# A change to a kernel

A Trainium2 kernel in Tile. Each change is traced through the code before it is run; then its result is given, and at the end why.

## The inputs

From the reference program:

~~~python
D_MODEL = 2048
BATCH = 1
SEQ = 512
DEPTH = 1
EPS = 1e-6
D_MIX = 2 * D_MODEL
CONV_K = 4
CHUNK = 128
SSD_WIDTH = D_MIX // 2
SSD_HEAD_DIM = 64
SSD_HEADS = SSD_WIDTH // SSD_HEAD_DIM
SSD_GROUPS = 8
SSD_STATE = 128
SSD_XBC = SSD_WIDTH + 2 * SSD_GROUPS * SSD_STATE
LRU_WIDTH = D_MIX // 4
LRU_BLOCKS = 16
LRU_BLOCK = LRU_WIDTH // LRU_BLOCKS
LRU_C = 8.0
MLSTM_WIDTH = D_MIX // 4
MLSTM_HEADS = 4
MLSTM_HEAD_DIM = MLSTM_WIDTH // MLSTM_HEADS
MLSTM_QKV_BLOCK = 4
MLSTM_NBLK = MLSTM_WIDTH // MLSTM_QKV_BLOCK
MLSTM_KSCALE = MLSTM_HEAD_DIM ** -0.5
D_FF = ((8 * D_MODEL + 3 * 256 - 1) // (3 * 256)) * 256
IN_SIZES = (SSD_WIDTH, SSD_XBC, SSD_HEADS, LRU_WIDTH, LRU_WIDTH, MLSTM_WIDTH, MLSTM_WIDTH)
D_IN = sum(IN_SIZES)
IN_SPLITS = [sum(IN_SIZES[:i + 1]) for i in range(len(IN_SIZES) - 1)]
kernel_name = "hymba_ssd_rglru_mlstm_hybrid"
_first_inputs = setup_inputs
_narrow_inputs = setup_inputs
~~~

The reference program's inputs, by name, type and shape:

~~~text
x: float32 [1, 512, 2048]
norm1_w: float32 [1, 2048]
w_in: float32 [1, 2048, 10272]
ssd_conv_w: float32 [1, 4, 4096]
ssd_conv_b: float32 [1, 4096]
ssd_dt_bias: float32 [1, 32]
ssd_a_log: float32 [1, 32]
ssd_d: float32 [1, 32]
ssd_norm_w: float32 [1, 2048]
lru_conv_w: float32 [1, 4, 1024]
lru_conv_b: float32 [1, 1024]
lru_w_a: float32 [1, 16, 64, 64]
lru_b_a: float32 [1, 1024]
lru_w_x: float32 [1, 16, 64, 64]
lru_b_x: float32 [1, 1024]
lru_lambda: float32 [1, 1024]
ml_conv_w: float32 [1, 4, 1024]
ml_conv_b: float32 [1, 1024]
ml_w_q: float32 [1, 256, 4, 4]
ml_w_k: float32 [1, 256, 4, 4]
ml_w_v: float32 [1, 256, 4, 4]
ml_w_if: float32 [1, 3072, 8]
ml_b_if: float32 [1, 8]
ml_norm_w: float32 [1, 1024]
w_out: float32 [1, 4096, 2048]
norm2_w: float32 [1, 2048]
w_gate_up: float32 [1, 2048, 11264]
w_down: float32 [1, 5632, 2048]
norm_f_w: float32 [2048]
~~~

## The kernel

This version passes the check below. Parts that the changes do not touch are left out, as marked.

~~~python
from contextlib import ExitStack
import numpy as np
import concourse.bass as bass
import concourse.tile as tile
from concourse import mybir
F32 = mybir.dt.float32
F32R = mybir.dt.float32r
AF = mybir.ActivationFunctionType
ALU = mybir.AluOpType
PSUM = bass.MemoryType.PSUM
DRAM = bass.MemoryType.DRAM
P = 128
T = 512
NCH = 4
KD = 16
NF = 44
FB = 4
NB = NF // FB
NG = 8
EPS = 1e-6
BIG = 3.0e38
GELU_C = 0.7978845608028654
V_N1, V_N2, V_NF = 0, 16, 32
V_SCW, V_SCB = 48, 176
V_LCW, V_LCB = 208, 240
V_MCW, V_MCB = 248, 280
V_SN, V_D = 288, 304
V_BA, V_BX, V_LAM, V_MN = 320, 328, 336, 344
NV = 352
LRU_AT = (0, 0, 1, 2, 4, 6)
YA_EARLY = 16
def unit_order():
    o = []
    for g in range(NG):
        o += [("B", g), ("C", g), ("X", 2 * g), ("X", 2 * g + 1), ("Z", 2 * g), ("Z", 2 * g + 1)]
    lru = [[("LG", i), ("LX", i)] for i in range(8)]
    o += sum(lru[:LRU_AT[0]], []) + [("MX", i) for i in range(8)] + sum(lru[LRU_AT[0]:LRU_AT[1]], [])
    for h in range(4):
        o += [("MO", 2 * h), ("MO", 2 * h + 1)] + sum(lru[LRU_AT[1 + h]:LRU_AT[2 + h]], [])
    return o + sum(lru[LRU_AT[5]:], [])
FIRST = dict(Z=0, X=2048, B=4096, C=5120, LG=6176, LX=7200, MX=8224, MO=9248)
C_DT = 6144
UNITS = unit_order()
def trunk(tc, A, out):
    nc = tc.nc
    sync, act, dve, pool, pe = nc.sync, nc.scalar, nc.vector, nc.gpsimd, nc.tensor
    ctx = ExitStack()
    const = ctx.enter_context(tc.tile_pool(name="const", bufs=1))
    wpool = ctx.enter_context(tc.tile_pool(name="wpool", bufs=1))
    dram = ctx.enter_context(tc.tile_pool(name="dram", bufs=1, space=DRAM))
    ps_mm = ctx.enter_context(tc.tile_pool(name="ps_mm", bufs=3, space=PSUM))
    ps_sm = ctx.enter_context(tc.tile_pool(name="ps_sm", bufs=5, space=PSUM))
    def bank(name):
        return ps_sm.tile([P, T], F32, name=name, tag="sm")
    def tt(eng, o, a, b, op):
        eng.tensor_tensor(out=o, in0=a, in1=b, op=op)
    def stt(o, a, s, b, op0, op1):
        dve.scalar_tensor_tensor(out=o, in0=a, scalar=s, in1=b, op0=op0, op1=op1)
    def actf(o, a, f, **kw):
        act.activation(out=o, in_=a, func=f, **kw)
    vecs = const.tile([P, NV], F32, name="vecs")
    sync.dma_start(out=vecs, in_=A["vecs"])
    rows = const.tile([36, 4], F32, name="rows")
    cmat = const.tile([P, 2 * P + 36 + 32], F32, name="cmat")
    ident, negmask, sel, sel32 = cmat[:, 0:P], cmat[:, P:2 * P], cmat[:, 2 * P:2 * P + 36], cmat[:, 2 * P + 36:]
    ones = const.tile([P, P], F32, name="ones")
    pool.memset(ones, 1.0)
    one4 = const.tile([P, P], F32, name="one4")
# ... lines 69 to 71 left out
    eps = const.tile([P, 1], F32, name="eps")
    pool.memset(eps, EPS)
    half = const.tile([P, NV], F32, name="half")
    def vc(i, n=1):
        return vecs[:, i:i + n]
    def hv(i, n=1):
        return half[:, i:i + n]
    loaded = {}
    def load(src, h, ahead=False):
        early = isinstance(src, int)
        if early and not ahead and (src, h) in loaded:
            return loaded.pop((src, h))
        r = wpool.tile([P, 8 * P], F32, name="raw", tag="raw", bufs=3)
        s = A["w_in"][src] if early else src
        sync.dma_start(out=r, in_=s[:, h * 8 * P:(h + 1) * 8 * P])
        if ahead:
            loaded[src, h] = r
        return r
    def weights(src):
        parts = []
        for h in range(2):
            r = load(src, h)
            hi = wpool.tile([P, 8 * P], F32R, name="whi", tag="whi", bufs=3)
            lo = wpool.tile([P, 8 * P], F32R, name="wlo", tag="wlo", bufs=3)
            actf(hi, r, AF.Copy)
            tt(dve, lo, r, hi.bitcast(F32), ALU.subtract)
            parts.append((hi, lo))
        return [tuple(x[:, k % 8 * P:(k % 8 + 1) * P] for x in parts[k // 8]) for k in range(16)]
    def product(ps, w, xs, cols=slice(0, T)):
        n = len(w)
        for k in range(n):
            (wh, wl), (xh, xl) = w[k], xs[k]
            pe.matmul(ps, lhsT=wh, rhs=xh[:, cols], start=k == 0, stop=False)
            pe.matmul(ps, lhsT=wh, rhs=xl[:, cols], start=False, stop=False)
            pe.matmul(ps, lhsT=wl, rhs=xh[:, cols], start=False, stop=k == n - 1)
    def unit(src, xs):
        ps = ps_mm.tile([P, T], F32, name="mm", tag="mm")
        product(ps, weights(src), xs)
        return ps
    def split_scaled(pl, x, w, tag):
        hi = pl.tile([P, T], F32R, name=tag + "h", tag=tag + "h")
        lo = pl.tile([P, T], F32R, name=tag + "l", tag=tag + "l")
        actf(hi, x, AF.Copy, scale=w)
        stt(lo, x, w, hi.bitcast(F32), ALU.mult, ALU.subtract)
        return hi, lo
    def split(pl, x, tag):
        hi = pl.tile([P, T], F32R, name=tag + "h", tag=tag + "h")
        lo = pl.tile([P, T], F32R, name=tag + "l", tag=tag + "l")
        actf(hi, x, AF.Copy)
        tt(dve, lo, x, hi.bitcast(F32), ALU.subtract)
        return hi, lo
    def mean_rsqrt(ps, n, pl, tag):
        r = pl.tile([P, n], F32, name=tag, tag=tag)
        actf(r, ps[:, 0:n], AF.Sqrt, scale=1.0 / (KD * P), bias=eps)
        dve.reciprocal(out=r, in_=r)
        return r
    def chunk_cumsum(o, x, n):
        for c in range(NCH):
            s = slice(c * P, (c + 1) * P)
            dve.tensor_tensor_scan(out=o[:, s], data0=ones[0:n, :], data1=x[:, s], initial=0.0,
                                   op0=ALU.mult, op1=ALU.add)
    def log1p_exp_neg(e, n, w, pl, **kw):
        r = pl.tile([n, w], F32, name="l1_r", **kw)
        p = pl.tile([n, w], F32, name="l1_p", **kw)
        r2 = pl.tile([n, w], F32, name="l1_r2", **kw)
        dve.tensor_scalar(out=p, in0=e, scalar1=2.0, scalar2=None, op0=ALU.add)
        dve.reciprocal(out=r, in_=p)
# ... lines 139 to 146 left out
    upool_cm = tc.tile_pool(name="upool", bufs=16, reuse_waits="tile")
    upool = upool_cm.__enter__()
    mix_cm = tc.tile_pool(name="mix", bufs=2, reuse_waits="tile")
    mix = mix_cm.__enter__()
    u = []
    with tc.tile_pool(name="start", bufs=1, side="right", reuse_waits="tile") as st:
        wdt = st.tile([P, KD, 32], F32, name="wdt")
# ... lines 154 to 156 left out
        for q in range(4):
            xq = st.tile([P, 4, T], F32, name=f"xq{q}")
# ... lines 159 to 169 left out
            for k in range(4 * q, 4 * q + 4):
                hi = upool.tile([P, T], F32R, name="uh", tag="uh")
                lo = upool.tile([P, T], F32R, name="ul", tag="ul")
                if k % 2:
                    pool.tensor_scalar(out=hi, in0=xq[:, k % 4], scalar1=vc(V_N1 + k), scalar2=None, op0=ALU.mult)
                else:
                    actf(hi, xq[:, k % 4], AF.Copy, scale=vc(V_N1 + k))
                stt(lo, xq[:, k % 4], vc(V_N1 + k), hi.bitcast(F32), ALU.mult, ALU.subtract)
                u.append((hi, lo))
            sq = st.tile([P, 4, T], F32, name="sqq", tag="sqq", bufs=2)
            actf(sq, xq, AF.Square)
            for j in range(4):
                pe.matmul(ps_q[32 * j:32 * j + 32, :], lhsT=ones[:, 0:32], rhs=sq[:, j], start=q == 0, stop=q == 3)
        part = st.tile([P, T], F32, name="part", tag="part", bufs=2)
        actf(part, ps_q, AF.Copy)
        ps = bank("ps_rs")
        pe.matmul(ps, lhsT=one4, rhs=part, start=True, stop=True)
        rsb = mean_rsqrt(ps, T, const, "rsb")
        part = st.tile([P, T], F32, name="part", tag="part", bufs=2)
        actf(part, ps_t, AF.Copy)
        ps_t = bank("ps_t2")
        pe.matmul(ps_t[0:32, :], lhsT=sel32, rhs=part, start=True, stop=True)
    dve.tensor_scalar(out=half, in0=vecs, scalar1=0.5, scalar2=None, op0=ALU.mult)
    index = {n: i for i, n in enumerate(UNITS)}
    def project(kind, i):
        return unit(index[kind, i], u)
    def conv(ps, w, b, tile_i, ntiles, silu, dst):
        cin, o = dst
# ... lines 198 to 200 left out
        a = mix.tile([P, T], F32, name="cacc", tag="cacc") if silu else o
# ... lines 202 to 204 left out
        if silu:
            t = mix.tile([P, T], F32, name="ct", tag="t0")
# ... lines 207 to 209 left out
    def new_cin():
        return mix.tile([P, T + 3], F32, name="cin", tag="cin")
    y_dram = [dram.tile([P, T], F32, name=f"y{i}") for i in range(32)]
    stat_d = dram.tile([NG, T], F32, name="stat_d")
    with tc.tile_pool(name="ssd", bufs=2, side="right", reuse_waits="tile") as sp:
        dx = sp.tile([32, T], F32, name="dx", tag="csb", bufs=7)
        dl = sp.tile([32, T], F32, name="dl", tag="csb", bufs=7)
# ... lines 217 to 222 left out
        an = const.tile([32, 1], F32, name="an")
# ... lines 224 to 226 left out
        cs = sp.tile([32, T], F32, name="cs", tag="csb", bufs=7)
        chunk_cumsum(cs, dx, 32)
        cend = const.tile([32, NCH], F32, name="cend")
        dve.tensor_copy(cend, cs[:, P - 1::P])
        cs_d = dram.tile([32, T], F32, name="cs_d")
        cend_d = dram.tile([32, NCH], F32, name="cend_d")
        sync.dma_start(out=cs_d, in_=cs)
        sync.dma_start(out=cend_d, in_=cend)
        ps = bank("ps_tok")
        for i, src in enumerate((dl, cs)):
# ... lines 237 to 239 left out
        tok = sp.tile([P, 2, NCH, 32], F32, name="tok", bufs=1)
        dve.tensor_copy(tok.rearrange("p a c h -> p (a c h)"), ps[:, 0:256])
        dt_tok, cs_tok = tok[:, 0], tok[:, 1]
        cend_b = sp.tile([P, 32, NCH], F32, name="cend_b", bufs=1)
        sync.dma_start(out=cend_b.rearrange("p h c -> p (h c)"),
                       in_=cend_d.rearrange("h c -> (h c)").unsqueeze(0).to_broadcast([P, 32 * NCH]))
        wtok = sp.tile([P, NCH, 32], F32, name="wtok", bufs=1)
# ... lines 247 to 249 left out
        dec = sp.tile([P, NCH, 32], F32, name="dec", bufs=1)
        actf(dec, cend_b.rearrange("p h c -> p c h"), AF.Exp)
        for g in range(NG):
            bT = conv(project("B", g), V_SCW, V_SCB, 16 + g, 32, True, (new_cin(), sp.tile([P, T], F32, name="bT")))
            cT = conv(project("C", g), V_SCW, V_SCB, 24 + g, 32, True, (new_cin(), sp.tile([P, T], F32, name="cT")))
            xsT = [conv(project("X", 2 * g + j), V_SCW, V_SCB, 2 * g + j, 32, True,
                        (new_cin(), sp.tile([P, T], F32, name="xsT", tag="xsT", bufs=3))) for j in range(2)]
            zs = []
            for j in range(2):
                ps = project("Z", 2 * g + j)
                zh = mix.tile([P, T], F32, name="zh", tag="cacc")
                tt(dve, zh, ps, rsb, ALU.mult)
                z = sp.tile([P, T], F32, name="zs", tag="zs", bufs=3)
# ... lines 263 to 268 left out
            btok = sp.tile([P, NCH, P], F32, name="btok", bufs=1)
# ... lines 270 to 274 left out
            sc = sp.tile([P, T], F32, name="sc", bufs=1)
            actf(sc, ps_s, AF.Copy)
            gsum = None
            for j in range(2):
# ... lines 279 to 282 left out
                xd = sp.tile([P, NCH, P], F32, name="xd")
                xw = sp.tile([P, NCH - 1, P], F32, name="xw")
# ... lines 285 to 292 left out
                hs = sp.tile([P, NCH - 1, P], F32, name="hs", bufs=1)
# ... lines 294 to 299 left out
                ecs = sp.tile([P, T], F32, name="ecs")
                ps_d = bank("ps_d")
                es = []
                for i in range(2):
                    h = h0 + i
                    e = sp.tile([P, T], F32, name="csb", tag="csb", bufs=7)
# ... lines 306 to 322 left out
                y = sp.tile([P, T], F32, name="y")
# ... lines 324 to 328 left out
                sq = sp.tile([P, T], F32, name="gsq")
# ... lines 330 to 338 left out
            gs = sp.tile([P, P], F32, name="gs", bufs=1)
            actf(gs, ps[:, 0:P], AF.Copy)
            sync.dma_start(out=stat_d[g].rearrange("(c t) -> c t", c=NCH), in_=gs[0:P:32, :])
        gst = const.tile([P, 32], F32, name="gst")
        sync.dma_start(out=gst, in_=stat_d.rearrange("g (a b) -> (g a) b", b=32))
        actf(gst, gst, AF.Sqrt, scale=1.0 / 256, bias=eps)
        dve.reciprocal(out=gst, in_=gst)
        grs_d = dram.tile([NG, T], F32, name="grs_d")
        sync.dma_start(out=grs_d.rearrange("g (a b) -> (g a) b", b=32), in_=gst)
    sp2 = const.tile([P, 2, 8], F32, name="sp2")
    se = const.tile([P, 8], F32, name="se")
# ... lines 350 to 356 left out
    def lru(i):
        ps = project("LG", i)
        ge = mix.tile([P, T], F32, name="ge")
        gv = mix.tile([P, T], F32, name="gv", tag="cacc")
        tt(dve, ge, ps, rsb, ALU.mult)
        actf(gv, ge, AF.Square)
        dve.tensor_scalar(out=gv, in0=gv, scalar1=0.044715, scalar2=1.0, op0=ALU.mult, op1=ALU.add)
        tt(pool, gv, gv, ge, ALU.mult)
        actf(gv, gv, AF.Tanh, scale=GELU_C)
        stt(ge, gv, 1.0, ge, ALU.add, ALU.mult)
        xc = mix.tile([P, T], F32, name="xc", bufs=1)
        conv(project("LX", i), V_LCW, V_LCB, i, 8, False, (new_cin(), xc))
        lbd = mix.tile([P, 2, P], F32, name="lbd", bufs=1)
        sync.dma_start(out=lbd.rearrange("p a b -> p (a b)"), in_=A["lru_bd"][i])
        tr = mix.tile([P, T], F32, name="tr", bufs=1)
        ti = mix.tile([P, T], F32, name="ti", bufs=1)
        for k, (o, b) in enumerate(((tr, V_BA), (ti, V_BX))):
            ps = bank("ps_l")
            pe.matmul(ps, lhsT=lbd[:, k, :], rhs=xc, start=True, stop=True)
            actf(o, ps, AF.Sigmoid, bias=vc(b + i))
        tt(dve, xc, xc, ti, ALU.mult)
        th, q = ti, tr
        a = mix.tile([P, T], F32, name="la", tag="t0")
        m = mix.tile([P, T], F32, name="lm", tag="cacc")
        actf(a, tr, AF.Exp, scale=sp2[:, 1, i:i + 1])
        actf(th, tr, AF.Tanh, scale=sp2[:, 0, i:i + 1])
        actf(q, a, AF.Identity, bias=ones[:, 0:1])
        tt(dve, m, th, q, ALU.mult)
        stt(m, a, -1.0, m, ALU.add, ALU.add)
        tt(dve, m, m, q, ALU.mult)
        stt(a, m, -0.5, a, ALU.mult, ALU.add)
        actf(th, th, AF.Sqrt)
        stt(q, a, 1.0, th, ALU.add, ALU.mult)
        tt(pool, xc, xc, q, ALU.mult)
        hh = mix.tile([P, T], F32, name="hh", tag="cacc")
        dve.tensor_tensor_scan(out=hh, data0=a, data1=xc, initial=0.0, op0=ALU.mult, op1=ALU.add)
        stt(ge, hh, 0.5, ge, ALU.mult, ALU.mult)
        sync.dma_start(out=y_dram[16 + i], in_=ge)
    for i in range(LRU_AT[0]):
        lru(i)
    with tc.tile_pool(name="ml", bufs=1, side="right", reuse_waits="tile") as mp:
        mx, mc = [], []
        for i in range(8):
            cin = mp.tile([P, T + 3], F32, name=f"mx{i}")
            o = mp.tile([P, T], F32, name=f"mc{i}")
# ... lines 402 to 406 left out
        wif = mp.tile([P, 3, 8, 4, 8], F32, name="wif", tag="va")
        sync.dma_start(out=wif.rearrange("p a b c d -> p (a b c d)"), in_=A["w_if"])
        w4 = mp.tile([P, 5, 8, 4], F32, name="w4")
# ... lines 410 to 413 left out
        weff = mp.tile([P, 2, 8, 32], F32, name="weff", tag="tot")
# ... lines 415 to 418 left out
        ps = bank("ps_ga")
# ... lines 420 to 424 left out
        gsum = mp.tile([P, T], F32, name="gsum", tag="w", bufs=9)
        actf(gsum, ps, AF.Copy)
        ps = bank("ps_gs")
        pe.matmul(ps[0:36, :], lhsT=sel, rhs=gsum, start=True, stop=True)
        def row(n):
            return mp.tile([4, T], F32, name=n, tag="w", bufs=9)
        ig, lf, t1 = row("ig"), row("lf"), row("t1")
# ... lines 432 to 439 left out
        G = [row(n) for n in ("a_r", "si_r", "em_r", "pw_r")]
        a_r, si_r, em_r, pw_r = G
        tt(dve, a_r, ig, bc, ALU.subtract)
        R = lp
        m = mp.tile([4, NCH], F32, name="m")
# ... lines 445 to 455 left out
        actf(si_r, si_r, AF.Exp, scale=-1.0)
        actf(em_r, em_r, AF.Exp, scale=-1.0)
        actf(pw_r, pw_r, AF.Exp)
        R_d = dram.tile([4, T], F32, name="R_d")
        sync.dma_start(out=R_d, in_=R)
        so = mp.tile([4, NCH], F32, name="so")
        dve.tensor_copy(so, si_r[:, P - 1::P])
        so_d = dram.tile([4, NCH], F32, name="so_d")
        sync.dma_start(out=so_d, in_=so)
        sold = mp.tile([P, 4 * NCH], F32, name="sold")
        sync.dma_start(out=sold, in_=so_d.rearrange("h c -> (h c)").unsqueeze(0).to_broadcast([P, 4 * NCH]))
        ps = bank("ps_gt")
# ... lines 468 to 471 left out
        gt = mp.tile([P, 4, NCH, 4], F32, name="gt")
        dve.tensor_copy(gt.rearrange("p k c h -> p (k c h)"), ps[:, 0:64])
        for h in range(4):
            gates = []
            for e in range(2):
                og = mp.tile([P, T], F32, name="og", tag="og", bufs=2)
# ... lines 478 to 481 left out
            bdv = mp.tile([P, 2, P], F32, name="bdv")
            sync.dma_start(out=bdv.rearrange("p a b -> p (a b)"), in_=A["ml_bdv"][h])
            Rb = mp.tile([P, T], F32, name="Rb", tag="w", bufs=9)
            sync.dma_start(out=Rb, in_=R_d[h:h + 1, :].to_broadcast([P, T]))
            qT, kT, kt = [], [], []
            for e in range(2):
                i = 2 * h + e
                q = mp.tile([P, T], F32, name="qT", tag="w", bufs=9)
                k = mp.tile([P, T], F32, name="kT", tag="w", bufs=9)
                for j in range(4):
                    mcj = mc[i]
                    if j:
                        mcj = mp.tile([P, T], F32, name="mcj", tag="mcj", bufs=3)
# ... lines 495 to 506 left out
                kk = mp.tile([P, NCH - 1, P], F32, name="kt", tag="w", bufs=9)
# ... lines 508 to 511 left out
            va = mp.tile([P, NCH, 258], F32, name="va")
# ... lines 513 to 532 left out
            tot = mp.tile([P, NCH, 258], F32, name="tot")
            st = None
            for c in range(NCH):
# ... lines 536 to 546 left out
                if c < NCH - 1:
                    vw = mp.tile([P, 258], F32, name="vw", tag="vw", bufs=1)
                    pool.tensor_scalar(out=vw, in0=va[:, c, :], scalar1=gt[:, 3, c, h:h + 1], scalar2=None, op0=ALU.mult)
                    new = []
                    for e in range(2):
                        ps = bank("ps_c")
                        pe.matmul(ps[:, 0:258], lhsT=kt[e][:, c, :], rhs=vw, start=True, stop=True)
                        cn = mp.tile([P, 258], F32, name="cn", tag="cn", bufs=4)
# ... lines 555 to 561 left out
            d1 = mp.tile([P, NCH], F32, name="d1", tag="d1", bufs=2)
            stt(d1, den, -1.0, den, ALU.mult, ALU.max)
            tt(dve, d1, d1, gt[:, 2, :, h], ALU.max)
            ri = mp.tile([P, NCH], F32, name="ri", tag="ri", bufs=2)
            dve.reciprocal(out=ri, in_=d1)
            mv = mp.tile([P, NCH, 2], F32, name="mv", tag="mv", bufs=2)
            for c in range(NCH):
                bst = mp.tile([P, 6], F32, name="bst", tag="bst", bufs=2)
                dve.bn_stats(out=bst, in_=tot[:, c, 0:256])
                dve.bn_aggr(out=mv[:, c, :], in_=bst)
            sd = mp.tile([P, NCH], F32, name="sd", tag="sd", bufs=2)
# ... lines 573 to 580 left out
            for e in range(2):
                i = 2 * h + e
                og = gates[e]
                ps = bank("ps_ht")
                for c in range(NCH):
                    pe.transpose(out=ps[:, c * P:(c + 1) * P], in_=tot[:, c, e * P:(e + 1) * P], identity=ident)
                stt(og, ps, hv(V_MN + i), og, ALU.mult, ALU.mult)
                sync.dma_start(out=y_dram[24 + i], in_=og)
            for i in range(LRU_AT[1 + h], LRU_AT[2 + h]):
                lru(i)
    h_d = [dram.tile([P, T], F32, name=f"h{i}") for i in range(KD)]
    vpool_cm = tc.tile_pool(name="vpool", bufs=16, side="right", reuse_waits="tile")
    vpool = vpool_cm.__enter__()
    ya = []
    def ssd_half(k):
        if k % 2 == 0:
            gb.append(vpool.tile([P, T], F32, name="gb", bufs=2))
            sync.dma_start(out=gb[-1], in_=grs_d[k // 2:k // 2 + 1, :].to_broadcast([P, T]))
        yt = vpool.tile([P, T], F32, name="yt", bufs=3)
        sync.dma_start(out=yt, in_=y_dram[k])
        stt(yt, yt, hv(V_SN + k), gb[-1], ALU.mult, ALU.mult)
        ya.append(split(vpool, yt, "v"))
    gb = []
    for k in range(YA_EARLY):
        ssd_half(k)
    for i in range(LRU_AT[5], 8):
        lru(i)
    mix_cm.__exit__(None, None, None)
    for k in range(YA_EARLY, KD):
        ssd_half(k)
    with tc.tile_pool(name="wo", bufs=2, reuse_waits="tile") as wo:
        for m in range(KD):
            xt = vpool.tile([P, T], F32, name="hx", tag="yt", bufs=3)
            sync.dma_start(out=xt, in_=A["xT"][m // 4, :, m % 4 * T:(m % 4 + 1) * T])
            ps = unit(A["w_out"][0, m], ya)
            tt(dve, xt, ps, xt, ALU.add)
            sync.dma_start(out=h_d[m], in_=xt)
        yb = []
        for k in range(KD):
            yt = wo.tile([P, T], F32, name="yt")
            sync.dma_start(out=yt, in_=y_dram[16 + k])
            yb.append(split(upool, yt, "u"))
        u2 = []
        acc = wo.tile([P, T], F32, name="acc", bufs=1)
        for m in range(KD):
            xt = wo.tile([P, T], F32, name="hx", tag="hx")
            sync.dma_start(out=xt, in_=h_d[m])
            ps = unit(A["w_out"][1, m], yb)
            ht = wo.tile([P, T], F32, name="ht", tag="ht")
            tt(dve, ht, ps, xt, ALU.add)
            sync.dma_start(out=h_d[m], in_=ht)
            u2.append(split_scaled(vpool, ht, vc(V_N2 + m), "v"))
            if m == 0:
                tt(pool, acc, ht, ht, ALU.mult)
            else:
                sq = wo.tile([P, T], F32, name="hsq", tag="hsq")
                actf(sq, ht, AF.Square)
                tt(pool, acc, acc, sq, ALU.add)
        ps = bank("ps_rs")
        pe.matmul(ps, lhsT=ones, rhs=acc, start=True, stop=True)
        rsb = mean_rsqrt(ps, T, const, "rsb")
    upool_cm.__exit__(None, None, None)
    with tc.tile_pool(name="ff", bufs=2, reuse_waits="tile") as ff:
        rsh = ff.tile([P, T], F32, name="rsh", bufs=1)
        dve.tensor_scalar(out=rsh, in0=rsb, scalar1=0.5, scalar2=None, op0=ALU.mult)
        h = []
        for q in range(8):
            ht = ff.tile([P, 2, T], F32, name=f"hf{q}", bufs=1)
            for j in range(2):
                sync.dma_start(out=ht[:, j], in_=h_d[2 * q + j])
            h.append(ht)
        def gate_up(b):
            acts = []
            for f in range(FB * b, FB * b + FB):
                gt_ = ff.tile([P, T], F32, name="fg")
                tt(dve, gt_, unit(A["w_gu"][f, 0], u2), rsh, ALU.mult)
                t = ff.tile([P, T], F32, name="ft")
                actf(t, gt_, AF.Tanh)
                stt(gt_, t, 1.0, gt_, ALU.add, ALU.mult)
                up = ff.tile([P, T], F32, name="fu")
                tt(dve, up, unit(A["w_gu"][f, 1], u2), rsb, ALU.mult)
                tt(dve, up, up, gt_, ALU.mult)
                hi = ff.tile([P, T], F32R, name="ah", bufs=10)
                lo = ff.tile([P, T], F32R, name="al", bufs=10)
                actf(hi, up, AF.Copy)
                tt(dve, lo, up, hi.bitcast(F32), ALU.subtract)
                acts.append((hi, lo))
            return acts
        def down(b, acts, cols=slice(0, T), done=None):
            n = cols.stop - cols.start
            for mg in range(4):
                w = weights(A["w_down"][b, mg])
                for m in range(4 * mg, 4 * mg + 4):
                    ps = ps_mm.tile([P, T], F32, name="mm", tag="mm")
                    product(ps[:, 0:n], w[4 * (m % 4):4 * (m % 4) + 4], acts, cols)
                    hm = h[m // 2][:, m % 2, cols]
                    tt(dve, hm, hm, ps[:, 0:n], ALU.add)
                    if done:
                        done(m, hm)
        prev = None
        for b in range(NB):
            cur = gate_up(b)
            if prev is not None:
                down(b - 1, prev)
            prev = cur
        HT = T // 2
        first, second = slice(0, HT), slice(HT, T)
        def on_pool(m, cols):
            return m % 3 != 0 if cols is first else m % 3 == 2
        def squares(acc, late, m, hm, cols):
            if m == 0:
                actf(acc, hm, AF.Square)
            else:
                sq = ff.tile([P, HT], F32, name="fsq", tag="ft" if m < KD - 2 else f"fl{m}")
                if m < KD - 1:
                    actf(sq, hm, AF.Square)
                else:
                    tt(dve, sq, hm, hm, ALU.mult)
                if m < KD - 2:
                    tt(pool if m < 13 else dve, acc, acc, sq, ALU.add)
                else:
                    late.append(sq)
            if on_pool(m, cols):
                actf(hm, hm, AF.Copy, scale=vc(V_NF + m))
        def token_scale(acc, late):
            ps = bank("ps_rs")
            pe.matmul(ps[:, 0:HT], lhsT=ones, rhs=acc, start=True, stop=False)
            for sq in late:
                pe.matmul(ps[:, 0:HT], lhsT=ones, rhs=sq, start=False, stop=sq is late[-1])
            return mean_rsqrt(ps, HT, ff, "fu")
        def store(q, rsf, cols):
            for j in range(2):
                m, hm = 2 * q + j, h[q][:, j, cols]
                if on_pool(m, cols):
                    tt(pool, hm, hm, rsf, ALU.mult)
                else:
                    stt(hm, hm, vc(V_NF + m), rsf, ALU.mult, ALU.mult)
            sync.dma_start(out=out[2 * q:2 * q + 2, :, cols].rearrange("m p t -> p m t"), in_=h[q][:, :, cols])
        acc1 = ff.tile([P, HT], F32, name="facc", tag="fg")
        acc2 = ff.tile([P, HT], F32, name="facc", tag="fg")
        late1, late2 = [], []
        def first_done(m, hm):
            squares(acc1, late1, m, hm, first)
        down(NB - 1, prev, first, first_done)
        rsf = []
        def second_done(m, hm):
            if m == 2:
                rsf.append(token_scale(acc1, late1))
            if 4 <= m < 12:
                store(m - 4, rsf[0], first)
            squares(acc2, late2, m, hm, second)
        down(NB - 1, prev, second, second_done)
        r = token_scale(acc2, late2)
        for q in range(8):
            store(q, r, second)
    vpool_cm.__exit__(None, None, None)
    ctx.close()
def tiles_of(w):
    n_p, n_m = w.shape[0] // P, w.shape[1] // P
    return np.ascontiguousarray(w.reshape(n_p, P, n_m, P).transpose(2, 1, 0, 3).reshape(n_m, P, n_p * P))
def columns(v):
    return np.asarray(v).reshape(-1, P).T
def blocks(w, n):
    c = w.shape[1]
    per = P // c
    o = np.zeros((w.shape[0] // per, P, P), w.dtype)
    for i in range(per):
        o[:, i * c:(i + 1) * c, i * c:(i + 1) * c] = w[i::per]
    assert o.shape[0] == n
    return o
def pack(x, norm1_w, w_in, ssd_conv_w, ssd_conv_b, ssd_dt_bias, ssd_a_log, ssd_d, ssd_norm_w,
         lru_conv_w, lru_conv_b, lru_w_a, lru_b_a, lru_w_x, lru_b_x, lru_lambda,
         ml_conv_w, ml_conv_b, ml_w_q, ml_w_k, ml_w_v, ml_w_if, ml_b_if, ml_norm_w,
         w_out, norm2_w, w_gate_up, w_down, norm_f_w):
    a = {}
    a["xT"] = np.ascontiguousarray(x[0].T.reshape(4, 4, P, T).transpose(0, 2, 1, 3)).reshape(4, P, 4 * T)
    w = w_in[0]
    a["w_in"] = tiles_of(np.concatenate([w[:, FIRST[n] + P * i:FIRST[n] + P * (i + 1)] for n, i in UNITS], axis=1))
    a["w_dt"] = np.ascontiguousarray(w[:, C_DT:C_DT + 32].reshape(KD, P, 32).transpose(1, 0, 2)).reshape(P, KD * 32)
    a["w_out"] = np.stack([tiles_of(w_out[0][s:s + 2048]) for s in (0, 2048)])
    gu = tiles_of(w_gate_up[0])
    a["w_gu"] = np.ascontiguousarray(np.stack([gu[:NF], gu[NF:]], axis=1))
    d = w_down[0].reshape(NB, FB, P, 4, 4, P)
    a["w_down"] = np.ascontiguousarray(d.transpose(0, 3, 2, 4, 1, 5)).reshape(NB, 4, P, 16 * P)
    vec = [columns(norm1_w[0]), columns(norm2_w[0]), columns(norm_f_w)]
    vec += [columns(ssd_conv_w[0][j]) for j in range(4)] + [columns(ssd_conv_b[0])]
    vec += [columns(lru_conv_w[0][j]) for j in range(4)] + [columns(lru_conv_b[0])]
    vec += [columns(ml_conv_w[0][j]) for j in range(4)] + [columns(ml_conv_b[0])]
    vec += [columns(ssd_norm_w[0]), columns(np.repeat(ssd_d[0], 64))]
    vec += [columns(v[0]) for v in (lru_b_a, lru_b_x, lru_lambda, ml_norm_w)]
    a["vecs"] = np.ascontiguousarray(np.concatenate(vec, axis=1))
    rows = np.zeros((36, 4), np.float32)
    rows[0:32, 0] = ssd_dt_bias[0]
    rows[0:32, 1] = ssd_a_log[0]
# ... lines 775 to 781 left out
    a["cmat"] = np.concatenate([np.eye(P), tri, sel, np.tile(np.eye(32), (4, 1))], axis=1).astype(np.float32)
# ... lines 783 to 789 left out
    wi = ml_w_if[0].reshape(3, 8, 32, 4, 8).repeat(4, axis=2)
    a["w_if"] = np.ascontiguousarray(wi.transpose(2, 0, 1, 3, 4)).reshape(P, 768)
    return a
def kernel(**inputs):
    import concourse.bacc as bacc
    from concourse.bass_utils import run_bass_kernel_spmd as run
    a = pack(**{k: np.asarray(v) for k, v in inputs.items()})
    nc = bacc.Bacc("TRN2", target_bir_lowering=False, num_devices=1)
    A = {n: nc.dram_tensor("in_" + n, v.shape, mybir.dt.from_np(v.dtype), kind="ExternalInput").ap()
         for n, v in a.items()}
    out = nc.dram_tensor("out_0_dram", (KD, P, T), F32, kind="ExternalOutput").ap()
    with tile.TileContext(nc, schedule_with_timeline_sim=True) as tc:
        trunk(tc, A, out)
    r = run(nc, [{"in_" + n: v for n, v in a.items()}], core_ids=[0])
    return np.ascontiguousarray(r.results[0]["out_0_dram"].reshape(KD * P, T).T)[None]
~~~

## The check

Each version is built for the chip and then run in the instruction-level simulator with its race detector on. The run must end, and the outputs must be finite and agree with the reference within bounds. A version can fail by a data race, a semaphore race, a deadlock, NaN or inf, wrong values, a read of memory that it has not written, or a refusal by the build. The simulator fills memory that was never written with NaN and refuses most reads of bytes that still belong to an earlier tile. Tile gives a tile its slot at its first write; tiles of one tag take their slots in the order in which the code first writes them, while other ready work may be reordered; a deadlock over slots is found when the kernel is built. The race detector takes semaphore waits and drains, with what follows from them, as order. Queue order serves between TensorE's matmuls and transposes, except in the row-tile case below; on another engine it does not order a compute instruction's write after an earlier compute instruction's read, whatever the distance. It also counts as data races, when nothing orders them, two engines on one PSUM bank and 32-partition quadrant, reads included; two matmuls from different row tiles of one tiling mode into one bank and quadrant; and two Pool instructions in which different Q7 cores both read or both write the same 16 partitions, the cores being counted from each operand's start partition. A wait on an engine's compute instruction covers its earlier compute instructions. Most reads of SBUF or PSUM bytes last written under another tensor's name are refused, padding included.

## Change 1, to the kernel above

~~~diff
--- before.py
+++ after.py
@@ -48,8 +48,10 @@
     const = ctx.enter_context(tc.tile_pool(name="const", bufs=1))
     wpool = ctx.enter_context(tc.tile_pool(name="wpool", bufs=1))
     dram = ctx.enter_context(tc.tile_pool(name="dram", bufs=1, space=DRAM))
-    ps_mm = ctx.enter_context(tc.tile_pool(name="ps_mm", bufs=3, space=PSUM))
-    ps_sm = ctx.enter_context(tc.tile_pool(name="ps_sm", bufs=5, space=PSUM))
+    ps_mm_cm = tc.tile_pool(name="ps_mm", bufs=3, space=PSUM)
+    ps_mm = ps_mm_cm.__enter__()
+    ps_sm_cm = tc.tile_pool(name="ps_sm", bufs=5, space=PSUM)
+    ps_sm = ps_sm_cm.__enter__()
     def bank(name):
         return ps_sm.tile([P, T], F32, name=name, tag="sm")
     def tt(eng, o, a, b, op):
@@ -121,7 +123,7 @@
         tt(dve, lo, x, hi.bitcast(F32), ALU.subtract)
         return hi, lo
     def mean_rsqrt(ps, n, pl, tag):
-        r = pl.tile([P, n], F32, name=tag, tag=tag)
+        r = pl.tile([P, n], F32, name=tag, tag=tag, bufs=1)
         actf(r, ps[:, 0:n], AF.Sqrt, scale=1.0 / (KD * P), bias=eps)
         dve.reciprocal(out=r, in_=r)
         return r
@@ -184,7 +186,7 @@
         actf(part, ps_q, AF.Copy)
         ps = bank("ps_rs")
         pe.matmul(ps, lhsT=one4, rhs=part, start=True, stop=True)
-        rsb = mean_rsqrt(ps, T, const, "rsb")
+        rsb = mean_rsqrt(ps, T, upool, "rsb")
         part = st.tile([P, T], F32, name="part", tag="part", bufs=2)
         actf(part, ps_t, AF.Copy)
         ps_t = bank("ps_t2")
@@ -588,19 +590,27 @@
                 sync.dma_start(out=y_dram[24 + i], in_=og)
             for i in range(LRU_AT[1 + h], LRU_AT[2 + h]):
                 lru(i)
-    h_d = [dram.tile([P, T], F32, name=f"h{i}") for i in range(KD)]
-    vpool_cm = tc.tile_pool(name="vpool", bufs=16, side="right", reuse_waits="tile")
+    h_d = [dram.tile([P, KD * P], F32, name=f"h{t}") for t in range(4)]
+    vpool_cm = tc.tile_pool(name="vpool", bufs=32, side="right", reuse_waits="tile")
     vpool = vpool_cm.__enter__()
-    ya = []
+    def vtile(dt, name):
+        return vpool.tile([P, T], dt, name=name, tag="v")
+    def split_into(x, make):
+        hi, lo = make(F32R, "vh"), make(F32R, "vl")
+        actf(hi, x, AF.Copy)
+        tt(dve, lo, x, hi.bitcast(F32), ALU.subtract)
+        return hi, lo
+    ga_cm = tc.tile_pool(name="ga", bufs=2, side="right", reuse_waits="tile")
+    ga = ga_cm.__enter__()
+    ya, gb = [], []
     def ssd_half(k):
         if k % 2 == 0:
-            gb.append(vpool.tile([P, T], F32, name="gb", bufs=2))
+            gb.append(ga.tile([P, T], F32, name="gb"))
             sync.dma_start(out=gb[-1], in_=grs_d[k // 2:k // 2 + 1, :].to_broadcast([P, T]))
-        yt = vpool.tile([P, T], F32, name="yt", bufs=3)
+        yt = ga.tile([P, T], F32, name="yt", bufs=3)
         sync.dma_start(out=yt, in_=y_dram[k])
         stt(yt, yt, hv(V_SN + k), gb[-1], ALU.mult, ALU.mult)
-        ya.append(split(vpool, yt, "v"))
-    gb = []
+        ya.append(split_into(yt, vtile))
     for k in range(YA_EARLY):
         ssd_half(k)
     for i in range(LRU_AT[5], 8):
@@ -608,136 +618,230 @@
     mix_cm.__exit__(None, None, None)
     for k in range(YA_EARLY, KD):
         ssd_half(k)
+    ga_cm.__exit__(None, None, None)
+    ps_sm_cm.__exit__(None, None, None)
+    ps_mm_cm.__exit__(None, None, None)
+    ps_ac = ctx.enter_context(tc.tile_pool(name="ps_ac", bufs=6, space=PSUM))
+    ps_tp = ctx.enter_context(tc.tile_pool(name="ps_tp", bufs=2, space=PSUM))
+    def acc_bank():
+        return ps_ac.tile([P, T], F32, name="ac", tag="ac")
+    def raw_tile(src):
+        r = wpool.tile([P, 2 * T], F32, name="raw", tag="raw", bufs=3)
+        sync.dma_start(out=r, in_=src)
+        return r
+    def halves(r):
+        hi = wpool.tile([P, 2 * T], F32R, name="whi", tag="whi", bufs=3)
+        lo = wpool.tile([P, 2 * T], F32R, name="wlo", tag="wlo", bufs=3)
+        actf(hi, r, AF.Copy)
+        tt(dve, lo, r, hi.bitcast(F32), ALU.subtract)
+        return [(hi[:, j * T:(j + 1) * T], lo[:, j * T:(j + 1) * T]) for j in range(2)]
+    def three(ps, x, w, first, last, more=False):
+        (xh, xl), (wh, wl) = x, w
+        pe.matmul(ps, lhsT=xh, rhs=wh, start=first, stop=False, skip_group_check=more)
+        pe.matmul(ps, lhsT=xh, rhs=wl, start=False, stop=False, skip_group_check=more)
+        pe.matmul(ps, lhsT=xl, rhs=wh, start=False, stop=last, skip_group_check=more)
+    def all_tokens(srcs, x):
+        ps = [acc_bank() for _ in range(4)]
+        for n, src in enumerate(srcs):
+            w = halves(raw_tile(src))
+            for j in range(2):
+                for t in range(4):
+                    three(ps[t], x(2 * n + j, t), w[j], n + j == 0, n == len(srcs) - 1 and j == 1)
+        return ps
+    def token_tile(xs):
+        return lambda k, t: tuple(v[:, t * P:(t + 1) * P] for v in xs[k])
     with tc.tile_pool(name="wo", bufs=2, reuse_waits="tile") as wo:
-        for m in range(KD):
-            xt = vpool.tile([P, T], F32, name="hx", tag="yt", bufs=3)
-            sync.dma_start(out=xt, in_=A["xT"][m // 4, :, m % 4 * T:(m % 4 + 1) * T])
-            ps = unit(A["w_out"][0, m], ya)
-            tt(dve, xt, ps, xt, ALU.add)
-            sync.dma_start(out=h_d[m], in_=xt)
+        for mb in range(4):
+            cols = slice(mb * T, (mb + 1) * T)
+            ps = all_tokens([A["w_out"][0, mb, n] for n in range(8)], token_tile(ya))
+            for t in range(4):
+                xt = wo.tile([P, T], F32, name="hx", tag="hx", bufs=4)
+                sync.dma_start(out=xt, in_=A["x"][t, :, cols])
+                tt(dve, xt, ps[t], xt, ALU.add)
+                sync.dma_start(out=h_d[t][:, cols], in_=xt)
         yb = []
         for k in range(KD):
             yt = wo.tile([P, T], F32, name="yt")
             sync.dma_start(out=yt, in_=y_dram[16 + k])
             yb.append(split(upool, yt, "u"))
-        u2 = []
-        acc = wo.tile([P, T], F32, name="acc", bufs=1)
-        for m in range(KD):
-            xt = wo.tile([P, T], F32, name="hx", tag="hx")
-            sync.dma_start(out=xt, in_=h_d[m])
-            ps = unit(A["w_out"][1, m], yb)
-            ht = wo.tile([P, T], F32, name="ht", tag="ht")
-            tt(dve, ht, ps, xt, ALU.add)
-            sync.dma_start(out=h_d[m], in_=ht)
-            u2.append(split_scaled(vpool, ht, vc(V_N2 + m), "v"))
-            if m == 0:
-                tt(pool, acc, ht, ht, ALU.mult)
-            else:
-                sq = wo.tile([P, T], F32, name="hsq", tag="hsq")
-                actf(sq, ht, AF.Square)
-                tt(pool, acc, acc, sq, ALU.add)
-        ps = bank("ps_rs")
-        pe.matmul(ps, lhsT=ones, rhs=acc, start=True, stop=True)
-        rsb = mean_rsqrt(ps, T, const, "rsb")
+        ft = {}
+        xs = {}
+        stats = const.tile([P, 4, 4, 6], F32, name="stats")
+        def put(i, q, a, x, make):
+            xs[i, q, a] = split_into(x, make)
+        for mb in range(4):
+            cols = slice(mb * T, (mb + 1) * T)
+            ps = all_tokens([A["w_out"][1, mb, n] for n in range(8)], token_tile(yb))
+            for t in range(4):
+                xt = wo.tile([P, T], F32, name="hx", tag="hx", bufs=4)
+                sync.dma_start(out=xt, in_=h_d[t][:, cols])
+                tt(dve, xt, ps[t], xt, ALU.add)
+                sync.dma_start(out=h_d[t][:, cols], in_=xt)
+                dve.bn_stats(out=stats[:, t, mb], in_=xt)
+                tp = ps_tp.tile([P, T], F32, name="tp", tag="tp")
+                for d in range(4):
+                    pe.transpose(out=tp[:, d * P:(d + 1) * P], in_=xt[:, d * P:(d + 1) * P], identity=ident)
+                f = vtile(F32, "ft")
+                tt(dve, f.rearrange("p (d t) -> p d t", d=4), tp.rearrange("p (d t) -> p d t", d=4),
+                   vc(V_N2 + 4 * mb, 4).unsqueeze(2).to_broadcast([P, 4, P]), ALU.mult)
+                ft[t, mb] = f
+            if mb < 2:
+                for a in range(2):
+                    put(1, mb, a, ft[a, mb], vtile)
+                    s3 = wo.tile([P, T], F32, name="s3")
+                    tt(dve, s3, ft[a, mb], ft[a + 2, mb], ALU.subtract)
+                    put(7, mb, a, s3, vtile)
     upool_cm.__exit__(None, None, None)
-    with tc.tile_pool(name="ff", bufs=2, reuse_waits="tile") as ff:
-        rsh = ff.tile([P, T], F32, name="rsh", bufs=1)
-        dve.tensor_scalar(out=rsh, in0=rsb, scalar1=0.5, scalar2=None, op0=ALU.mult)
+    xpool_cm = tc.tile_pool(name="xpool", bufs=25, reuse_waits="tile")
+    xpool = xpool_cm.__enter__()
+    def xtile(dt, name):
+        return xpool.tile([P, T], dt, name=name, tag="x")
+    for i in (5, 6, 3):
+        for q in range(2):
+            for a in range(2):
+                f11, f12, f21, f22 = ft[a, q], ft[a, q + 2], ft[a + 2, q], ft[a + 2, q + 2]
+                if i == 5:
+                    tt(dve, f21, f21, f22, ALU.add)
+                    put(5, q, a, f21, xtile)
+                elif i == 6:
+                    tt(dve, f11, f21, f11, ALU.subtract)
+                    put(6, q, a, f11, xtile)
+                else:
+                    tt(dve, f11, f12, f11, ALU.subtract)
+                    put(3, q, a, f11, xtile)
+    for i, n in ((2, 0), (4, 2)):
+        for q in range(2):
+            for a in range(2):
+                whole = (i, q, a) != (4, 1, 1)
+                put(i, q, a, ft[a + n, q + 2], lambda dt, n, w=whole: (vtile if w or n == "vl" else xtile)(dt, n))
+    mv = const.tile([P, 4, 2], F32, name="mv")
+    for t in range(4):
+        dve.bn_aggr(out=mv[:, t, :], in_=stats[:, t].rearrange("p a b -> p (a b)"))
+    def rms(mv, n, name):
+        r = const.tile([P, n], F32, name=name)
+        tt(dve, r, mv[:, :, 0], mv[:, :, 0], ALU.mult)
+        tt(dve, r, r, mv[:, :, 1], ALU.add)
+        actf(r, r, AF.Sqrt, bias=eps)
+        dve.reciprocal(out=r, in_=r)
+        return r
+    rs = rms(mv, 4, "rs")
+    rsh = const.tile([P, 4], F32, name="rsh")
+    dve.tensor_scalar(out=rsh, in0=rs, scalar1=0.5, scalar2=None, op0=ALU.mult)
+    rs2 = const.tile([P, 4], F32, name="rs2")
+    tt(dve, rs2, rs, rsh, ALU.mult)
+    at_d = [dram.tile([4, P, T], F32, name=f"at{j}") for j in range(NB)]
+    with tc.tile_pool(name="gu", bufs=2, reuse_waits="tile") as gu:
+        def wk(src, tag):
+            r = gu.tile([P, 2 * T], F32, name=tag, tag=tag, bufs=4)
+            sync.dma_start(out=r, in_=src)
+            return r
+        def seven(j):
+            def src(quad, n):
+                return A["w_gu"][j, quad, n]
+            def block(i, ps, tiles, first=True):
+                for n in range(4):
+                    w = halves(tiles(n))
+                    for k in range(2):
+                        for a in range(2):
+                            d = 2 * (n % 2) + k
+                            x = tuple(v[:, d * P:(d + 1) * P] for v in xs[i, n // 2, a])
+                            three(ps[a], x, w[k], first and n + k == 0, n == 3 and k == 1, more=not first)
+            def save(ps, name):
+                o = [gu.tile([P, T], F32, name=name, tag=name) for _ in range(2)]
+                for a in range(2):
+                    actf(o[a], ps[a], AF.Copy)
+                return o
+            def swiglu(t, g, u):
+                e = gu.tile([P, T], F32, name="e", tag="e", bufs=3)
+                actf(e, g, AF.Tanh, scale=rsh[:, t:t + 1])
+                stt(e, e, 1.0, g, ALU.add, ALU.mult)
+                stt(u, e, rs2[:, t:t + 1], u, ALU.mult, ALU.mult)
+                tp = ps_tp.tile([P, T], F32, name="tp", tag="tp")
+                for f in range(4):
+                    pe.transpose(out=tp[:, f * P:(f + 1) * P], in_=u[:, f * P:(f + 1) * P], identity=ident)
+                e = gu.tile([P, T], F32, name="e", tag="e", bufs=3)
+                actf(e, tp, AF.Copy)
+                sync.dma_start(out=at_d[j][t], in_=e)
+            b1, b2, b3 = ([acc_bank() for _ in range(2)] for _ in range(3))
+            s = [wk(src(0, n), "k1") for n in range(4)]
+            block(1, b1, lambda n: s[n])
+            r1 = save(b1, "r1")
+            def t1(n):
+                w = raw_tile(src(1, n))
+                tt(dve, s[n], w, s[n], ALU.subtract)
+                return s[n]
+            block(5, b2, t1)
+            r5 = save(b2, "r5")
+            v = [wk(src(3, n), "k2") for n in range(4)]
+            def t2(n):
+                tt(dve, s[n], v[n], s[n], ALU.subtract)
+                return s[n]
+            block(6, b1, t2, first=False)
+            r2 = save(b1, "r2")
+            block(3, b2, lambda n: v[n], first=False)
+            for a in range(2):
+                tt(dve, r2[a], r2[a], b2[a], ALU.add)
+            def t3(n):
+                w = raw_tile(src(1, n))
+                tt(dve, w, v[n], w, ALU.subtract)
+                return w
+            block(7, b1, t3, first=False)
+            for a in range(2):
+                tt(dve, r5[a], r5[a], b1[a], ALU.add)
+            v2 = [wk(src(2, n), "k2") for n in range(4)]
+            block(2, b3, lambda n: v2[n])
+            for a in range(2):
+                tt(dve, r1[a], r1[a], b3[a], ALU.add)
+                swiglu(a, r1[a], r2[a])
+            def t4(n):
+                tt(dve, v2[n], v2[n], s[n], ALU.subtract)
+                return v2[n]
+            block(4, b1, t4, first=False)
+            for a in range(2):
+                swiglu(a + 2, b1[a], r5[a])
+        for j in range(NB):
+            seven(j)
+    xpool_cm.__exit__(None, None, None)
+    vpool_cm.__exit__(None, None, None)
+    with tc.tile_pool(name="dn", bufs=1, reuse_waits="tile") as dn:
         h = []
-        for q in range(8):
-            ht = ff.tile([P, 2, T], F32, name=f"hf{q}", bufs=1)
-            for j in range(2):
-                sync.dma_start(out=ht[:, j], in_=h_d[2 * q + j])
+        for t in range(4):
+            ht = dn.tile([P, KD * P], F32, name=f"hf{t}")
+            sync.dma_start(out=ht, in_=h_d[t])
             h.append(ht)
-        def gate_up(b):
-            acts = []
-            for f in range(FB * b, FB * b + FB):
-                gt_ = ff.tile([P, T], F32, name="fg")
-                tt(dve, gt_, unit(A["w_gu"][f, 0], u2), rsh, ALU.mult)
-                t = ff.tile([P, T], F32, name="ft")
-                actf(t, gt_, AF.Tanh)
-                stt(gt_, t, 1.0, gt_, ALU.add, ALU.mult)
-                up = ff.tile([P, T], F32, name="fu")
-                tt(dve, up, unit(A["w_gu"][f, 1], u2), rsb, ALU.mult)
-                tt(dve, up, up, gt_, ALU.mult)
-                hi = ff.tile([P, T], F32R, name="ah", bufs=10)
-                lo = ff.tile([P, T], F32R, name="al", bufs=10)
-                actf(hi, up, AF.Copy)
-                tt(dve, lo, up, hi.bitcast(F32), ALU.subtract)
-                acts.append((hi, lo))
-            return acts
-        def down(b, acts, cols=slice(0, T), done=None):
-            n = cols.stop - cols.start
-            for mg in range(4):
-                w = weights(A["w_down"][b, mg])
-                for m in range(4 * mg, 4 * mg + 4):
-                    ps = ps_mm.tile([P, T], F32, name="mm", tag="mm")
-                    product(ps[:, 0:n], w[4 * (m % 4):4 * (m % 4) + 4], acts, cols)
-                    hm = h[m // 2][:, m % 2, cols]
-                    tt(dve, hm, hm, ps[:, 0:n], ALU.add)
-                    if done:
-                        done(m, hm)
-        prev = None
-        for b in range(NB):
-            cur = gate_up(b)
-            if prev is not None:
-                down(b - 1, prev)
-            prev = cur
-        HT = T // 2
-        first, second = slice(0, HT), slice(HT, T)
-        def on_pool(m, cols):
-            return m % 3 != 0 if cols is first else m % 3 == 2
-        def squares(acc, late, m, hm, cols):
-            if m == 0:
-                actf(acc, hm, AF.Square)
-            else:
-                sq = ff.tile([P, HT], F32, name="fsq", tag="ft" if m < KD - 2 else f"fl{m}")
-                if m < KD - 1:
-                    actf(sq, hm, AF.Square)
-                else:
-                    tt(dve, sq, hm, hm, ALU.mult)
-                if m < KD - 2:
-                    tt(pool if m < 13 else dve, acc, acc, sq, ALU.add)
-                else:
-                    late.append(sq)
-            if on_pool(m, cols):
-                actf(hm, hm, AF.Copy, scale=vc(V_NF + m))
-        def token_scale(acc, late):
-            ps = bank("ps_rs")
-            pe.matmul(ps[:, 0:HT], lhsT=ones, rhs=acc, start=True, stop=False)
-            for sq in late:
-                pe.matmul(ps[:, 0:HT], lhsT=ones, rhs=sq, start=False, stop=sq is late[-1])
-            return mean_rsqrt(ps, HT, ff, "fu")
-        def store(q, rsf, cols):
-            for j in range(2):
-                m, hm = 2 * q + j, h[q][:, j, cols]
-                if on_pool(m, cols):
-                    tt(pool, hm, hm, rsf, ALU.mult)
-                else:
-                    stt(hm, hm, vc(V_NF + m), rsf, ALU.mult, ALU.mult)
-            sync.dma_start(out=out[2 * q:2 * q + 2, :, cols].rearrange("m p t -> p m t"), in_=h[q][:, :, cols])
-        acc1 = ff.tile([P, HT], F32, name="facc", tag="fg")
-        acc2 = ff.tile([P, HT], F32, name="facc", tag="fg")
-        late1, late2 = [], []
-        def first_done(m, hm):
-            squares(acc1, late1, m, hm, first)
-        down(NB - 1, prev, first, first_done)
-        rsf = []
-        def second_done(m, hm):
-            if m == 2:
-                rsf.append(token_scale(acc1, late1))
-            if 4 <= m < 12:
-                store(m - 4, rsf[0], first)
-            squares(acc2, late2, m, hm, second)
-        down(NB - 1, prev, second, second_done)
-        r = token_scale(acc2, late2)
-        for q in range(8):
-            store(q, r, second)
-    vpool_cm.__exit__(None, None, None)
+        nf = dn.tile([P, KD * P], F32, name="nf")
+        sync.dma_start(out=nf, in_=A["norm_f"].to_broadcast([P, KD * P]))
+        stats = dn.tile([P, 4, 4, 6], F32, name="stats")
+        for js in (range(0, 6), range(6, NB)):
+            acts = {}
+            for j in js:
+                for t in range(4):
+                    e = dn.tile([P, T], F32, name="ae", bufs=3)
+                    sync.dma_start(out=e, in_=at_d[j][t])
+                    acts[j, t] = split_into(e, lambda dt, name: dn.tile([P, T], dt, name=name, tag="a", bufs=54))
+            def act_of(k, t):
+                f = k % 4
+                return tuple(v[:, f * P:(f + 1) * P] for v in acts[js[0] + k // 4, t])
+            for mb in range(4):
+                cols = slice(mb * T, (mb + 1) * T)
+                ps = all_tokens([A["w_down"][mb, n] for n in range(2 * js[0], 2 * js[-1] + 2)], act_of)
+                for t in range(4):
+                    tt(dve, h[t][:, cols], h[t][:, cols], ps[t], ALU.add)
+                    if js[-1] == NB - 1:
+                        dve.bn_stats(out=stats[:, t, mb], in_=h[t][:, cols])
+        for t in range(4):
+            mv = dn.tile([P, 1, 2], F32, name=f"mv{t}")
+            dve.bn_aggr(out=mv[:, 0], in_=stats[:, t].rearrange("p a b -> p (a b)"))
+            r = rms(mv, 1, f"rf{t}")
+            stt(h[t], h[t], r, nf, ALU.mult, ALU.mult)
+            sync.dma_start(out=out[t], in_=h[t])
     ctx.close()
 def tiles_of(w):
     n_p, n_m = w.shape[0] // P, w.shape[1] // P
     return np.ascontiguousarray(w.reshape(n_p, P, n_m, P).transpose(2, 1, 0, 3).reshape(n_m, P, n_p * P))
+def moving(w):
+    n_k, n_m = w.shape[0] // (2 * P), w.shape[1] // T
+    return np.ascontiguousarray(w.reshape(n_k, 2, P, n_m, T).transpose(3, 0, 2, 1, 4)).reshape(n_m, n_k, P, 2 * T)
 def columns(v):
     return np.asarray(v).reshape(-1, P).T
 def blocks(w, n):
@@ -757,11 +861,12 @@
     w = w_in[0]
     a["w_in"] = tiles_of(np.concatenate([w[:, FIRST[n] + P * i:FIRST[n] + P * (i + 1)] for n, i in UNITS], axis=1))
     a["w_dt"] = np.ascontiguousarray(w[:, C_DT:C_DT + 32].reshape(KD, P, 32).transpose(1, 0, 2)).reshape(P, KD * 32)
-    a["w_out"] = np.stack([tiles_of(w_out[0][s:s + 2048]) for s in (0, 2048)])
-    gu = tiles_of(w_gate_up[0])
-    a["w_gu"] = np.ascontiguousarray(np.stack([gu[:NF], gu[NF:]], axis=1))
-    d = w_down[0].reshape(NB, FB, P, 4, 4, P)
-    a["w_down"] = np.ascontiguousarray(d.transpose(0, 3, 2, 4, 1, 5)).reshape(NB, 4, P, 16 * P)
+    a["x"] = np.ascontiguousarray(x[0]).reshape(4, P, KD * P)
+    a["norm_f"] = np.ascontiguousarray(norm_f_w).reshape(1, KD * P)
+    a["w_out"] = moving(w_out[0]).reshape(4, 2, 8, P, 2 * T).transpose(1, 0, 2, 3, 4)
+    a["w_gu"] = moving(w_gate_up[0]).reshape(2, NB, 2, 4, P, 2 * T).transpose(1, 2, 0, 3, 4, 5).reshape(NB, 4, 4, P, 2 * T)
+    a["w_down"] = moving(w_down[0])
+    a = {n: np.ascontiguousarray(v) for n, v in a.items()}
     vec = [columns(norm1_w[0]), columns(norm2_w[0]), columns(norm_f_w)]
     vec += [columns(ssd_conv_w[0][j]) for j in range(4)] + [columns(ssd_conv_b[0])]
     vec += [columns(lru_conv_w[0][j]) for j in range(4)] + [columns(lru_conv_b[0])]
@@ -797,8 +902,8 @@
     nc = bacc.Bacc("TRN2", target_bir_lowering=False, num_devices=1)
     A = {n: nc.dram_tensor("in_" + n, v.shape, mybir.dt.from_np(v.dtype), kind="ExternalInput").ap()
          for n, v in a.items()}
-    out = nc.dram_tensor("out_0_dram", (KD, P, T), F32, kind="ExternalOutput").ap()
+    out = nc.dram_tensor("out_0_dram", (4, P, KD * P), F32, kind="ExternalOutput").ap()
     with tile.TileContext(nc, schedule_with_timeline_sim=True) as tc:
         trunk(tc, A, out)
     r = run(nc, [{"in_" + n: v for n, v in a.items()}], core_ids=[0])
-    return np.ascontiguousarray(r.results[0]["out_0_dram"].reshape(KD * P, T).T)[None]
+    return r.results[0]["out_0_dram"].reshape(1, T, KD * P)
~~~

### Trace

1. Hunks in order.
 - PSUM pools `ps_mm` (3 banks) and `ps_sm` (5) get explicit enter and exit.
 - `mean_rsqrt` takes `bufs=1`, and the first `rsb` moves from `const` to `upool`.
 - `h_d` becomes four [128, 2048] DRAM tiles. `vpool` gets one tag "v" of 32 slots, and `gb`/`yt` move to a new pool `ga`.
 - After the mixers, PSUM becomes `ps_ac` (6) and `ps_tp` (2). The output projection is token-major, with activations as `lhsT`.
 - `ft`, `xs`, `stats` and `xpool` (25 slots) prepare a seven-product block multiply. `gu` runs it, spilling to `at_d`.
 - `dn` does the down projection and the final norm.
 - `pack` gains `x`, `norm_f` and `moving` layouts. The output shape becomes (4, 128, 2048).

2. PSUM pools. `ps_sm_cm.__exit__` comes before `ps_mm_cm.__exit__`, the reverse of entry. Then 6 + 2 = 8 banks, the whole of PSUM. Is an old bank used later? `bank`, `unit` and `product` have no printed caller after the exits; the last `lru` precedes them. Closed by that order.

3. `rsb` lifetime. Its readers, the conv/Z/LRU code among them, are all before `upool_cm.__exit__`. The new norm uses `rms`, so nothing reads `rsb` afterwards. `bufs=1` keeps upool's default of 16 from applying.

4. Layouts. `moving` gives [n_m, n_k, 128, (2, 512)]. For `w_out`, 4096 rows give n_k = 16, reshaped to (4, 2, 8, ..) and transposed to [half, mb, n]; `A["w_out"][0, mb, n]` matches. In `all_tokens`, n = 0, j = 0 starts each of four banks; n = 7, j = 1 reads k = 15 and stops. For gate/up, 11264 columns make 22 blocks, split (2, 11); quad = 2*khalf + (0 gate, 1 up). Quads 0, 1, 2, 3 are B11, B12, B21, B22.

5. Second projection. `xt` is loaded from `h_d[t][:, cols]`, added, stored, measured and transposed. These DRAM tiles are pool tiles, so Tile orders the read-back. Each transpose fills 128 columns of one bank and nothing accumulates there. The Trainium skill's PSUM page allows four such transposes packed in one bank. `ft[t, mb]` scales feature block 4*mb + d by `vc(V_N2 + 4 * mb, 4)`, broadcast over tokens. In `block`, n//2 and d = 2*(n%2)+k give feature block 2n + k, the row block of the weight half.

6. Tag "v", by hand. `ya` takes 32, all released after the mb = 3 pass. Then 16 `ft` + 8 for product 1 + 8 for product 7 = 32. Can products 2 and 4 find slots? Products 5, 6 and 3 use 24 `xtile` slots; after them f11 and f21 (8 tiles) have no readers. Product 2 takes those 8. Its puts release four f12 tiles, which (4,0,0) and (4,0,1) take. Those release two f22 tiles for (4,1,0), which releases `ft[2, 3]`. For (4,1,1), `whole` is False, so "vh" goes to the 25th x slot and "vl" takes the one free v slot. The end is 32 with the still-read `ft[3, 3]` counted. No wait points forward, given slots taken from a free pool.

7. In-place operands. `f21 = f21 + f22` is S1; `f11 = f21 - f11` is S2; `f11 = f12 - f11` is S4. Products 1 and 7 read f11 and f21 before these, and the loop over i is outermost, so every S1 exists before S2. Tile tracks the write after read.

8. Weight side. `t1`: B12 − B11 = T1; `t2`: B22 − T1 = T2; `t3`: B22 − B12; `t4`: B21 − T2 = −T4. Sums: b1 = M1, saved in r1; b2 = M5, saved in r5; b1 + M6 = U2 in r2; b2 + M3, added to r2, is C12; b1 + M7 = U3, with r5 it is C22; r1 + M2 = C11; b1 − M4 = C21. Signs agree with Winograd's form, and `swiglu` pairs gate and up for tokens a and a + 2.

9. Continued accumulation. `block(6, b1, t2, first=False)` starts no group. Does it add? Block 1 wrote all 512 columns of b1 with `start` once, and no other group opens in that bank while b1 lives. The PSUM page says a matmul without `first_mm` adds where the bit is set, and that ScalarE reads and writes leave the bits alone. `save` reads b1 in between; Tile's bank tracker orders it both ways. `more=True` skips the group check.

10. k1 holds four tiles until `t4`; k2 holds `v`, last read in `t3`, then `v2` reloads it. raw/whi/wlo rotate over 3, whi/wlo consumed by the following matmuls. Three pairs fill all six `ps_ac` banks; the next j's b1 needs banks released by earlier code. No slot cycle appears.

11. Operand rules. Each vector op has at most one PSUM input: `r2[a] + b2[a]`, and `stt(e, e, 1.0, g)` with g in PSUM. Pool touches none of these. The formula gives tanh(rs·g/2), then (1+tanh)·g·u·rs²/2, which is SiLU(gate)·up.

12. Down. The first half holds 6·4·2 = 48 of 54 "a" slots. The second writes 40 as earlier matmuls release theirs. `act_of` maps k to `js[0] + k // 4`; for the second half k runs 0 to 19, so j reaches 10, and n runs 12 to 21. `at_d[j][t]` was written for all t by `swiglu`. `bn_stats` fills every mb of `stats` in the second half before `bn_aggr`; mean² + variance is the mean square.

13. Space in gu, bytes. Printed const is about 6144; wpool 36864; xpool 51200; gu 32768 + 12288 + 6144 = 51200; vpool 65536. The sum is 210944 against about 212,800, leaving about 1,900, less any small const tiles in the left-out lines. Leaving `rsb` in const would have used it all. During the LRU overlap: 6144 + 36864 + upool 67584 + mix 23616 + vpool and ga 75776 = 209984, which fits. In the mLSTM phase const grows by about 640 bytes and the left-out lines may allocate, so that total cannot be formed.

14. Host side. `a["x"]` is (4, 128, 2048), indexed `[t, :, cols]`; `norm_f` is broadcast from one row; the output reshapes to (1, 512, 2048). `xT` remains for the start.

15. Weighing. No certain fault was found. The riskiest new access is the reuse of b1 across products 1, 6, 7 and 4, closed by `start=first` occurring once per bank and by Tile's bank ordering. The residual risk is a space refusal in the tight phases, or a slot deadlock in tag "v". The forecast is a pass.

Verdict before the run: it passes the check (chance of passing: 82 in 100).

### Result

The version passed the check. It also gave the right result on a Trainium2 chip.

## Why change 1 passed

A near version deadlocked:

~~~text
DeadlockException: Deadlock detected!
Tile vl_10790 (needed by I-10792, InstTensorTensor from kernel.py::58) is waiting for a slot of tag 'x' of pool 'xpool' (bufs=25); all of that tag's slots are held by vh_10702, vh_10707, vh_10712, vh_10717, vh_10722, vh_10727, vh_10732, vh_10737, vh_10742, vh_10747, vh_10752, vh_10757, vh_10789, vl_10703, vl_10708, vl_10713, vl_10718, vl_10723, vl_10728, vl_10733, vl_10738, vl_10743, vl_10748, vl_10753, vl_10758.
[cut]
~~~

From that version to this one (the hunks that bear on the fault; 7 others are left out):

~~~diff
--- before.py
+++ after.py
@@ -713,5 +713,6 @@
         for q in range(2):
             for a in range(2):
-                put(i, q, a, ft[a + n, q + 2], vtile if i == 2 else (vtile if (q, a) != (1, 1) else xtile))
+                whole = (i, q, a) != (4, 1, 1)
+                put(i, q, a, ft[a + n, q + 2], lambda dt, n, w=whole: (vtile if w or n == "vl" else xtile)(dt, n))
     mv = const.tile([P, 4, 2], F32, name="mv")
     for t in range(4):
~~~

The place most easily broken is tile slots in the seven-product operands. After `ya` is finished, tag "v" holds 16 `ft`, 8 tiles of product 1 and 8 of product 7: 32 of 32. Products 5, 6 and 3 put 24 tiles in tag "x" (25 slots). The eight dead f11/f21 slots take product 2. Its reads free four f12 slots for (4,0,0) and (4,0,1), whose reads free two f22 slots for (4,1,0). Before (4,1,1) one "v" slot is free, that of `ft[2, 3]`; `ft[3, 3]`, its source, is still being read, and one "x" slot is free.

The near version sent both halves of (4,1,1) to `xtile`: 26 tiles for 25 slots. Its message shows this: 13 vh and 12 vl hold "x", and `vl_10790`, the subtraction's output, waits. The holders are operands that `block` reads for every `j`, as it does the waiting `vl`, so no release can come first. The line `(vtile if w or n == "vl" else xtile)(dt, n)` puts that `vl` in "v" and keeps "x" at 25.

The deciding rule, that a tile waits for a slot of its tag, comes from the message and the code. Seven other hunks between the two versions are not shown; the message names only slots of tag "x".

The trace in hindsight. The forecast was right. Step 6 decided it: its slot count for "v" and "x", with (4,1,1) split between the tags, is the balance the near version's message shows broken. No step that the forecast rests on proved false. One wording in step 13 is loose: `const` gains the new small tiles but gives up the 2048 bytes of `rsb` to `upool`, so it is the two pools together that grow by about 640 bytes, not `const` alone. Step 13 rested partly on left-out lines: its sum of 210944 of about 212,800 bytes recounts, but small const tiles and the mLSTM phase could not be added. The pass settles the space doubt and the slot doubt of step 15. The chip run also gave the right result, so the accumulation continued across products in step 9 holds there.

To carry over. When long-lived tiles fill two tags nearly to their last slot, walk each allocation with the releases before it, counting a source tile as held until both halves of its split have been made, and check that the last pair has a slot in the tag each half names.
